# A change to a kernel

A Trainium2 kernel in Tile. Each change is traced through the code before it is run; then its result is given, and at the end why.

## The inputs

From the reference program:

~~~python
D_MODEL = 1024
BATCH = 1
SEQ = 1024
DEPTH = 1
D_MIX = D_MODEL
ATTN_HEADS = 8
ATTN_KV_HEADS = 2
ATTN_HEAD_DIM = 64
ATTN_GROUP = ATTN_HEADS // ATTN_KV_HEADS
WINDOW = 128
BLOCK = 128
N_BUCKETS = 32
MAX_DISTANCE = 128
GDN_HEADS = 4
GDN_HEAD_DIM = 128
CONV_K = 5
CHUNK = 64
N_DIR = 2
D_FF = 4 * D_MODEL
EPS = 1e-6
ATTN_Q = ATTN_HEADS * ATTN_HEAD_DIM
ATTN_KV = ATTN_KV_HEADS * ATTN_HEAD_DIM
GDN_W = GDN_HEADS * GDN_HEAD_DIM
D_IN = ATTN_Q + 2 * ATTN_KV + 4 * GDN_W + 2 * N_DIR * GDN_HEADS
SPLIT_POINTS = (ATTN_Q,
                ATTN_Q + ATTN_KV,
                ATTN_Q + 2 * ATTN_KV,
                ATTN_Q + 2 * ATTN_KV + 3 * GDN_W,
                ATTN_Q + 2 * ATTN_KV + 4 * GDN_W,
                ATTN_Q + 2 * ATTN_KV + 4 * GDN_W + N_DIR * GDN_HEADS)
kernel_name = "hymba_swa_gdn_relu2_encoder"
_drawn_inputs = setup_inputs
def setup_inputs(seed: int = 0) -> dict:
    key = jax.random.key(seed)
    ks = jax.random.split(key, 16)
    nrm = lambda k, shape, scale: jax.random.normal(k, shape, dtype=jnp.float32) * scale
    gain = lambda k, shape: 1.0 + 0.02 * jax.random.normal(k, shape, dtype=jnp.float32)
    dt = jnp.exp(jax.random.uniform(ks[7], (DEPTH, N_DIR, GDN_HEADS), minval=math.log(1e-3), maxval=math.log(1e-1)))
    return {
        "x": nrm(ks[0], (BATCH, SEQ, D_MODEL), 1.0),
        "norm_mix_w": gain(ks[1], (DEPTH, D_MODEL)),
        "w_in": nrm(ks[2], (DEPTH, D_MODEL, D_IN), D_MODEL ** -0.5),
        "rel_bias": nrm(ks[3], (N_BUCKETS, ATTN_HEADS), 0.5),
        "attn_sink": nrm(ks[4], (DEPTH, ATTN_HEADS), 1.0),
        "conv_w": nrm(ks[5], (DEPTH, CONV_K, 3 * GDN_W), CONV_K ** -0.5),
        "gdn_a_log": jnp.log(jax.random.uniform(ks[6], (DEPTH, N_DIR, GDN_HEADS), minval=1.0, maxval=16.0)),
        "gdn_dt_bias": dt + jnp.log(-jnp.expm1(-dt)),
        "gdn_norm_w": gain(ks[8], (DEPTH, GDN_HEAD_DIM)),
        "w_out": nrm(ks[9], (DEPTH, D_MIX, D_MODEL), D_MIX ** -0.5),
        "norm_ffn_w": gain(ks[10], (DEPTH, D_MODEL)),
        "w_ffn_in": nrm(ks[11], (DEPTH, D_MODEL, D_FF), D_MODEL ** -0.5),
        "w_ffn_out": nrm(ks[12], (DEPTH, D_FF, D_MODEL), D_FF ** -0.5),
        "norm_final_w": gain(ks[13], (D_MODEL,)),
    }
def setup_inputs(seed=0):
    import zlib
    import numpy as np
    out = dict(_drawn_inputs(seed))
    spreads = {}
    factors = {'norm_mix_w': 3.943,
     'attn_sink': 64.0,
     'gdn_norm_w': 6.504,
     'norm_ffn_w': 11.493,
     'norm_final_w': 20.031,
     'rel_bias': 3.047}
    for name, (base, spread) in spreads.items():
        noise = np.random.default_rng([zlib.crc32(name.encode()), seed]).standard_normal(out[name].shape)
        drawn = base * np.exp(spread * noise) if base else spread * noise
        out[name] = __import__('jax').numpy.asarray(drawn.astype(out[name].dtype))
    for name, factor in factors.items():
        out[name] = (out[name] * factor).astype(out[name].dtype)
    return out
~~~

## The kernel

This version passes the check below. Parts that the changes do not touch are left out, as marked.

~~~python
import itertools
import numpy as np
import concourse.bass as bass
import concourse.tile as tile
from concourse import mybir
from concourse.masks import make_identity
F32 = mybir.dt.float32
F32R = mybir.dt.float32r
BF16 = mybir.dt.bfloat16
AF = mybir.ActivationFunctionType
ALU = mybir.AluOpType
AX = mybir.AxisListType
P = 128
SEQ = 1024
D = 1024
NT = SEQ // P
NK = D // P
HALF = 512
GH = 4
DFF = 4096
EPS = 1e-6
WINDOW = 128
NBUCKETS = 32
MAXDIST = 128
NEG = -1e30
C_AQ, C_AK, C_AV = 0, 512, 640
C_GQ, C_GK, C_GV, C_Z, C_AB = 768, 1280, 1792, 2304, 2816
SECOND = ("P1", "P2", "P6", "P5", "P7", "P3", "P4")
SECOND_RIGHT = {"P1": "B11", "P2": "B21", "P6": "T2", "P5": "T1", "P7": "T3", "P3": "B22", "P4": "N4"}
def bucket_onehot():
# ... lines 31 to 42 left out
    return out
def weave(*streams):
    live = [[0.0, i, g, w] for i, (g, w) in enumerate(streams)]
    while live:
        s = min(live, key=lambda e: (e[0], e[1]))
        try:
            v = next(s[2])
            s[0] += v / s[3]
            yield v
        except StopIteration:
            live.remove(s)
def run(gen):
    for _ in gen:
        pass
def chain(*gens):
    for g in gens:
        yield from g
class Block:
    def __init__(self, tc, io):
        self.tc, self.nc, self.io = tc, tc.nc, io
        self.n = 0
    def name(self, tag):
        self.n += 1
        return f"{tag}_{self.n}"
    def buf(self, tag, bufs, shape, dt=F32):
        return self.pool.tile(list(shape), dt, name=self.name(tag), tag=tag, bufs=bufs)
    def pg(self, shape=(P, SEQ), dt=F32):
        return self.buf("pg", 28, shape, dt)
    def sc(self, shape=(P, SEQ), dt=F32):
        return self.buf("sc", 4, shape, dt)
    def wr(self, shape=(P, 4, 256), dt=F32):
        return self.buf("wr", 4, shape, dt)
    def wh(self, shape=(P, SEQ), dt=F32R):
        return self.buf("wh", 3, shape, dt)
    def wl(self, shape=(P, SEQ), dt=F32R):
        return self.buf("wl", 3, shape, dt)
    def pt(self, shape=(P, HALF), dt=F32):
        return self.buf("pt", 12, shape, dt)
    def small(self, shape, bufs=12, tag="sm", dt=F32):
        return self.few.tile(list(shape), dt, name=self.name(tag), tag=tag, bufs=bufs)
    def ps(self, tag, shape=(P, HALF)):
        return self.psum.tile(list(shape), F32, name=self.name(tag), tag=tag, bufs=4)
    def split(self, raw, h, l, eng=None):
        nc = self.nc
        nc.scalar.copy(out=h, in_=raw)
        (eng or nc.gpsimd).tensor_tensor(out=l, in0=raw, in1=h.bitcast(F32), op=ALU.subtract)
    def mm3(self, ps, wh, wl, xh, xl, first, last, onto=False):
        nc = self.nc
        nc.tensor.matmul(ps, wh, xh, start=first, stop=False, skip_group_check=onto)
        nc.tensor.matmul(ps, wh, xl, start=False, stop=False, skip_group_check=onto)
        nc.tensor.matmul(ps, wl, xh, start=False, stop=last, skip_group_check=onto)
    def setup(self):
        nc, io, c = self.nc, self.io, self.const
        t = lambda name, shape, dt=F32: c.tile(list(shape), dt, name=name)
# ... lines 97 to 104 left out
        nc.gpsimd.memset(self.nhalf_exp, -0.5)
        rows = self.sc((77, P))
        for r, src in ((0, io["conv_w"].rearrange("o k (c p) -> (o k c) p", p=P)),
                       (60, io["norm_mix_w"].rearrange("o (k p) -> (o k) p", p=P)),
                       (68, io["norm_ffn_w"].rearrange("o (k p) -> (o k) p", p=P)), (76, io["gdn_norm_w"])):
            nc.scalar.dma_start(out=rows[r:r + src.shape[0], :], in_=src)
        ps = self.ps("psB", (P, 77))
# ... lines 112 to 116 left out
    def setup2(self):
        nc, io, c = self.nc, self.io, self.const
        t = lambda name, shape, dt=F32: c.tile(list(shape), dt, name=name)
# ... lines 120 to 122 left out
        self.tri = []
        for d, (cm, step) in enumerate(((-1, 1), (1, -1))):
            u = t(f"tri{d}", (P, P))
            nc.gpsimd.affine_select(out=u, in_=ones, pattern=[[step, P]], compare_op=ALU.is_ge, fill=0.0,
                                    base=0, channel_multiplier=cm)
            self.tri.append(u)
        self.identb = t("identb", (P, P), BF16)
        nc.gpsimd.tensor_copy(out=self.identb, in_=self.ident)
        self.maskb = []
        for d in range(2):
            m = t(f"maskb{d}", (P, P), BF16)
            nc.gpsimd.tensor_scalar(out=m, in0=self.tri[d], scalar1=-1.0, scalar2=-NEG, op0=ALU.add, op1=ALU.mult)
            self.maskb.append(m)
        self.selb, self.zero = t("selb", (P, 16), BF16), t("zero", (P, 1))
        nc.gpsimd.memset(self.zero, 0.0)
# ... lines 138 to 146 left out
        self.ssk, self.irk, self.rk2 = (self.head.tile([P, GH, NT], F32, name=n) for n in ("ssk", "irk", "rk2"))
        self.ssq = t("ssq", (P, GH, NT))
    def rstd(self, ss, out):
        nc = self.nc
        nc.gpsimd.tensor_scalar(out=ss, in0=ss, scalar1=1.0 / D, scalar2=EPS, op0=ALU.mult, op1=ALU.add)
        nc.gpsimd.tensor_tensor(out=out, in0=ss, in1=self.nhalf_exp[:, :1], op=ALU.pow)
    def load_x(self, t):
        x = self.pg((P, D))
        self.nc.sync.dma_start(out=x, in_=self.io["x"][0, t * P:(t + 1) * P, :])
        return x
    def norm_rows(self, x, dst=None):
        nc = self.nc
        ss, rs = self.small((P, 1)), self.small((P, 1))
        xs = dst if dst is not None else x
        scr = self.pt((P, D), BF16)
        nc.scalar.activation(out=scr, in_=x, func=AF.Square, accum_out=ss)
        self.rstd(ss, rs)
        nc.vector.tensor_scalar(out=xs, in0=x, scalar1=rs, scalar2=None, op0=ALU.mult)
        return xs
    def transpose_row(self, row, i, ps, k):
        self.nc.tensor.transpose(ps[:, i * P:(i + 1) * P], row[:, k * P:(k + 1) * P], self.ident)
    def split_rows(self, ps, w, k, out):
        nc = self.nc
        t = self.pg((P, 2, HALF), F32R)
        nc.scalar.activation(out=t[:, 0], in_=ps, func=AF.Copy, scale=w[:, k:k + 1])
        nc.vector.scalar_tensor_tensor(out=t[:, 1], in0=ps, scalar=w[:, k:k + 1], in1=t[:, 0].bitcast(F32),
                                       op0=ALU.mult, op1=ALU.subtract)
        out.append(t)
    def transpose_split(self, rows, w, pstag, out):
        for k in range(NK):
            ps = self.ps(pstag)
            for i in range(4):
                self.transpose_row(rows[i], i, ps, k)
            self.split_rows(ps, w, k, out)
            yield 0.5
    def transpose_first(self, rows, w, out):
        ps = [self.ps("psA" if k < 4 else "psB") for k in range(NK)]
        for i in range(4):
            for k in range(NK):
                self.transpose_row(rows[i], i, ps[k], k)
        for k in range(NK):
            self.split_rows(ps[k], w, k, out)
    def load_w(self, srcs):
        raws = []
        for kh in range(2):
            raw = self.wr()
            for sl, ap in srcs(kh):
                self.nc.sync.dma_start(out=raw[:, :, sl], in_=ap)
            raws.append(raw)
        return raws
    def w_cols(self, w, c0, n):
        return lambda kh: [(slice(0, n), w[kh * 512:(kh + 1) * 512, c0:c0 + n].rearrange("(k p) c -> p k c", p=P))]
    def split_w(self, raws, view):
        h, l = self.wh((P, NK, P)), self.wl((P, NK, P))
        for kh in range(2):
            self.split(view(raws[kh]), h[:, 4 * kh:4 * kh + 4, :], l[:, 4 * kh:4 * kh + 4, :])
        return h, l
    def gemm(self, ws, xs, pstag):
        ps = self.ps(pstag)
        for k in range(NK):
            self.mm3(ps, ws[0][:, k, :], ws[1][:, k, :], xs[k][:, 0], xs[k][:, 1], k == 0, k == NK - 1)
        return ps
    def pair(self, raws, order=None):
        ws = []
        for half in range(2):
            for i in range(2):
                if half == 0:
                    ws.append(self.split_w(raws, lambda r: r[:, :, i * P:(i + 1) * P]))
                yield i, half, self.gemm(ws[i], self.xt[half], "psA")
    def load_ab(self):
        raw = self.wr((P, NK, 16))
        self.nc.sync.dma_start(out=raw, in_=self.io["w_in"][0, :, C_AB:C_AB + 16].rearrange("(k p) c -> p k c", p=P))
        return raw
    def proj_ab(self, raw):
        nc = self.nc
        wt = self.wh((P, 2, NK, 32))
        whl, whz = wt[:, 0], wt[:, 1]
        nc.scalar.copy(out=whl[:, :, 0:16], in_=raw)
        nc.gpsimd.tensor_tensor(out=whl[:, :, 16:32], in0=raw, in1=whl[:, :, 0:16].bitcast(F32), op=ALU.subtract)
        nc.vector.tensor_copy(out=whz[:, :, 0:16], in_=whl[:, :, 0:16].bitcast(F32))
        zero = self.small((P, NK * 16), bufs=1, tag="zab")
        nc.gpsimd.memset(zero, 0.0)
        nc.vector.tensor_copy(out=whz[:, :, 16:32], in_=zero.rearrange("p (k c) -> p k c", k=NK))
        ab = self.sc((32, SEQ))
        for half in range(2):
            ps = self.ps("psA")
            for k in range(NK):
                x = self.xt[half][k]
                nc.tensor.matmul(ps[:32, :], whl[:, k, :], x[:, 0], start=k == 0, stop=False)
                nc.tensor.matmul(ps[:32, :], whz[:, k, :], x[:, 1], start=False, stop=k == NK - 1)
            nc.vector.tensor_copy(out=ab[:, half * HALF:(half + 1) * HALF], in_=ps[:32, :])
            yield
        ps = self.ps("psB", (P, NT, 32))
# ... lines 240 to 245 left out
    def gates(self, ps):
        nc = self.nc
        c = self.const
        mk = lambda name: c.tile([P, NT, 8], F32, name=name)
        tmp = lambda: self.small((P, NT, 8), bufs=6, tag="gt")
        vt = nc.vector
        bc = lambda a: a.unsqueeze(1).to_broadcast([P, NT, 8])
        u, nb = tmp(), tmp()
        vt.tensor_tensor(out=u, in0=ps[:, :, 0:8], in1=bc(self.dtb), op=ALU.add)
# ... lines 255 to 277 left out
        for d in range(2):
            sl = slice(4 * d, 4 * d + 4)
            nc.tensor.matmul(gps[:, 0, :, sl], self.tri[d], g[:, :, sl], start=True, stop=True)
        nc.tensor.matmul(gps[:, 1], self.ones, g, start=True, stop=True)
        gc2 = self.small((P, NT, 8), bufs=1, tag="gc2")
        self.ngc, self.egc, self.negc, self.egl, self.ew = (mk(n) for n in ("ngc", "egc", "negc", "egl", "ew"))
# ... lines 284 to 287 left out
        nc.scalar.activation(out=self.egl, in_=gps[:, 1], func=AF.Exp)
        vt.tensor_tensor(out=self.ew, in0=gps[:, 1], in1=gc2, op=ALU.subtract)
        nc.scalar.activation(out=self.ew, in_=self.ew, func=AF.Exp)
        tp = self.ps("psB", (64, P))
        nc.tensor.transpose(tp, gc2.rearrange("p c x -> p (c x)"), self.ident)
        rr = self.sc((64, 2, P))
        part = self.small((64, 3, P), bufs=1, tag="gparts", dt=BF16)
        nc.scalar.copy(out=part[:, 0, :], in_=tp)
        vt.tensor_copy(out=rr[:, 0, :], in_=part[:, 0, :])
        vt.tensor_tensor(out=rr[:, 1, :], in0=tp, in1=rr[:, 0, :], op=ALU.subtract)
        vt.tensor_copy(out=part[:, 1, :], in_=rr[:, 1, :])
        vt.tensor_copy(out=rr[:, 0, :], in_=part[:, 1, :])
        vt.tensor_tensor(out=part[:, 2, :], in0=rr[:, 1, :], in1=rr[:, 0, :], op=ALU.subtract)
        self.grow = c.tile([P, GH, P], BF16, name="grow")
# ... lines 302 to 306 left out
    def conv_silu(self, ct, raw, out):
        nc = self.nc
        acc = self.sc((P, SEQ)) if out is None else out
        w = self.conv[:, ct, :]
        nc.vector.tensor_scalar(out=acc, in0=raw[:, 2:2 + SEQ], scalar1=w[:, 2:3], scalar2=None, op0=ALU.mult)
        for j in (0, 1, 3, 4):
            nc.vector.scalar_tensor_tensor(out=acc, in0=raw[:, j:j + SEQ], scalar=w[:, j:j + 1], in1=acc,
                                           op0=ALU.mult, op1=ALU.add)
        nc.scalar.activation(out=acc, in_=acc, func=AF.Silu)
        return acc
    def proj_conv(self, c0, kind, raws=None):
        nc = self.nc
        for p in range(2):
            if raws is None:
                raws = self.load_w(self.w_cols(self.io["w_in"][0], c0 + 256 * p, 256))
            bufs = []
            for i, half, ps in self.pair(raws):
                if half == 0:
                    raw = self.sc((P, SEQ + P))
                    nc.gpsimd.memset(raw[:, 0:2], 0.0)
                    nc.gpsimd.memset(raw[:, SEQ + 2:SEQ + 4], 0.0)
                    bufs.append(raw)
                raw = bufs[i]
                nc.scalar.copy(out=raw[:, 2 + half * HALF:2 + (half + 1) * HALF], in_=ps)
                yield 5.2
                if half == 1:
                    h = 2 * p + i
                    ct = {"q": 0, "k": 4, "v": 8}[kind] + h
                    out = None if kind == "v" else self.pg()
                    out = self.conv_silu(ct, raw, out)
                    getattr(self, "head_" + kind)(h, out)
            raws = None
    def transposed(self, src, half, tag="psB"):
        nc = self.nc
        ps = self.ps(tag, (P, 4, P))
        for i in range(4):
            o = half * HALF + i * P
            nc.tensor.transpose(ps[:, i, :], src[:, o:o + P], self.ident)
        return ps
    def sumsq(self, ps, dst):
        scr = self.small((P, P), bufs=2, tag="scr")
        for i in range(4):
            self.nc.scalar.activation(out=scr, in_=ps[:, i, :], func=AF.Square, accum_out=dst[:, i:i + 1])
# ... lines 350 to 353 left out
        for half in range(2):
# ... lines 355 to 367 left out
    def head_q(self, h, out):
        self.qT[h] = out
        self.nc.sync.dma_start(out=self.qtd[h], in_=out)
        for half in range(2):
            ps = self.transposed(out, half)
            self.sumsq(ps, self.ssq[:, h, 4 * half:4 * half + 4])
    def head_v(self, h, out):
        nc = self.nc
        for half in range(2):
            ps = self.transposed(out, half)
            v = self.pt((P, 4, P))
            sl = slice(4 * half, 4 * half + 4)
            nc.vector.tensor_tensor(out=v, in0=ps, in1=self.irk[:, h, sl].unsqueeze(2).to_broadcast([P, 4, P]), op=ALU.mult)
            nc.sync.dma_start(out=self.kvd[sl, :, 1, h, :].rearrange("c t d -> t c d"), in_=v)
    def proj_z(self):
        nc = self.nc
        for p in range(2):
            raws = self.load_w(self.w_cols(self.io["w_in"][0], C_Z + 256 * p, 256))
            for i, half, ps in self.pair(raws):
                z = self.pt()
                nc.scalar.activation(out=z, in_=ps, func=AF.Silu)
                nc.sync.dma_start(out=self.zd[2 * p + i, :, half * HALF:(half + 1) * HALF], in_=z)
                yield 5.2
    def proj_attn(self):
        nc = self.nc
        w = self.io["w_in"][0]
        raws = self.load_w(self.w_cols(w, C_AK, 256))
        lo, up = slice(0, 64), slice(64, 128)
        self.kh, self.kl = [self.pg(dt=F32R) for _ in range(2)], [self.pg(dt=F32R) for _ in range(2)]
        for v, o in enumerate((up, lo)):
            nc.vector.tensor_copy(out=self.kl[v][o, :], in_=self.zero[o, :].to_broadcast([64, SEQ]))
        self.va = self.pg((P, NT, P))
        for i, half, ps in self.pair(raws):
            tok = slice(half * HALF, (half + 1) * HALF)
            t = self.pt()
            nc.vector.tensor_copy(out=t, in_=ps)
            if i == 0:
                swap = self.pt()
                nc.sync.dma_start(out=swap[up, :], in_=t[lo, :])
                nc.sync.dma_start(out=swap[lo, :], in_=t[up, :])
                for v, (r, o) in enumerate(((lo, up), (up, lo))):
                    nc.scalar.copy(out=self.kh[v][r, tok], in_=t[r, :])
                    nc.scalar.copy(out=self.kh[v][o, tok], in_=swap[o, :])
                    nc.gpsimd.tensor_tensor(out=self.kl[v][r, tok], in0=t[r, :], in1=self.kh[v][r, tok].bitcast(F32),
                                            op=ALU.subtract)
            else:
                pv = self.transposed(t, 0)
                nc.vector.tensor_copy(out=self.va[:, 4 * half:4 * half + 4, :], in_=pv)
            yield 5.2
        for kv in range(2):
            raws = self.load_w(self.w_cols(w, C_AQ + 256 * kv, 256))
            for i, half, ps in self.pair(raws):
                q, qh = self.pt(), self.pt(dt=F32R)
                nc.vector.tensor_scalar(out=q, in0=ps, scalar1=0.125, scalar2=None, op0=ALU.mult)
                nc.scalar.copy(out=qh, in_=q)
                nc.gpsimd.tensor_tensor(out=q, in0=q, in1=qh.bitcast(F32), op=ALU.subtract)
                for part, t in enumerate((qh.bitcast(F32), q)):
                    o = 64 * (kv ^ part)
                    for g in range(2):
                        nc.sync.dma_start(out=self.qad[kv, 2 * i + g, o:o + 64, half * HALF:(half + 1) * HALF],
                                          in_=t[64 * g:64 * g + 64, :])
                if i == 1 and half == 0:
                    self.qs.append(self.query(0, kv))
                yield 5.2
    def bias_rows(self):
        nc = self.nc
        rb = self.small((NBUCKETS + 1, 8), bufs=1, tag="rb")
        nc.gpsimd.memset(rb[NBUCKETS:NBUCKETS + 1, :], 1.0)
        nc.sync.dma_start(out=rb[0:NBUCKETS, :], in_=self.io["rel_bias"])
        oh = self.pt((NBUCKETS + 1, 512))
        nc.sync.dma_start(out=oh, in_=self.io["onehot"])
        ps = self.ps("psB")
        nc.tensor.matmul(ps[:8, :], rb, oh, start=True, stop=True)
        row = self.pt((8, 512))
        nc.vector.tensor_copy(out=row, in_=ps[:8, :])
        nc.sync.dma_start(out=self.biasd, in_=row.unsqueeze(1).to_broadcast([8, 32, 512]))
    def bias_table(self):
        self.bias = []
        for b in range(4):
            t = self.pg((P, 2, 3 * P))
            for m in range(4):
                src = bass.AP(tensor=self.biasd.tensor,
                              offset=self.biasd.offset + 2 * b * 32 * 512 + P - 1 - 32 * m,
                              ap=[[511, 32], [32 * 512, 2], [1, 3 * P]])
                self.nc.sync.dma_start(out=t[32 * m:32 * m + 32], in_=src)
            self.bias.append(t)
    def attn_scores(self, n, kv, mx, q, mk):
        nc = self.nc
        lo, hi = max(n - 1, 0), min(n + 2, NT)
        width, boff = (hi - lo) * P, (lo - (n - 1)) * P
        tiles = []
        for gp in range(2):
            s = mk((P, 2, 3 * P))
            for i in range(2):
                g = 2 * gp + i
                head = 4 * kv + g
                ps = self.ps("psA")
                keys = slice(lo * P, hi * P)
                nc.tensor.matmul(ps[:, :width], q[:, g, :], self.kh[kv][:, keys], start=True, stop=False)
                nc.tensor.matmul(ps[:, :width], q[:, g, :], self.kl[kv][:, keys], start=False, stop=True)
                nc.vector.tensor_tensor_reduce(out=s[:, i, :width], in0=ps[:, :width],
                                               in1=self.bias[head // 2][:, head % 2, boff:boff + width],
                                               op0=ALU.add, op1=ALU.max, scale=1.0, scalar=-3e38,
                                               accum_out=mx[:, g:g + 1])
            tiles.append(s)
        nm, es, sm = (self.small((P, 4), tag="nm", bufs=12) for _ in range(3))
        ns = self.nsink[:, 4 * kv:4 * kv + 4]
        nc.vector.scalar_tensor_tensor(out=nm, in0=mx, scalar=-1.0, in1=ns, op0=ALU.mult, op1=ALU.min)
        nc.vector.tensor_tensor(out=es, in0=nm, in1=ns, op=ALU.subtract)
        nc.scalar.activation(out=es, in_=es, func=AF.Exp)
        for g in range(4):
            s = tiles[g // 2][:, g % 2, :width]
            nc.scalar.activation(out=s, in_=s, func=AF.Exp, bias=nm[:, g:g + 1], accum_out=sm[:, g:g + 1])
        nc.vector.tensor_tensor(out=sm, in0=sm, in1=es, op=ALU.add)
        nc.vector.reciprocal(out=sm, in_=sm)
        for g in range(4):
            s = tiles[g // 2][:, g % 2, :width]
            (nc.gpsimd if g == 3 else nc.vector).tensor_scalar(out=s, in0=s, scalar1=sm[:, g:g + 1], scalar2=None,
                                                               op0=ALU.mult)
        return tiles, list(range(lo, hi))
    def attn_transpose(self, tiles, kbs):
        nc = self.nc
        out = []
        for j in range(len(kbs)):
            ps = self.ps("psA", (P, 4, P))
            for g in range(4):
                nc.tensor.transpose(ps[:, g, :], tiles[g // 2][:, g % 2, j * P:(j + 1) * P], self.ident)
            pt = self.pt((P, 4, P))
            nc.scalar.copy(out=pt, in_=ps)
            out.append(pt)
        return out
    def attn_value(self, n, pts, kbs):
        nc = self.nc
        ps = self.ps("psA")
        last = len(kbs) - 1
        for j in range(last, -1, -1):
            for kv in (1, 0):
                nc.tensor.matmul(ps[64 * kv:64 * kv + 64, :], self.va[:, kbs[j], 64 * kv:64 * kv + 64],
                                 pts[kv][j].rearrange("p g q -> p (g q)"), start=j == last, stop=j == 0)
        o = self.pt()
        nc.vector.tensor_copy(out=o, in_=ps)
        nc.sync.dma_start(out=self.mad[n], in_=o)
    def query(self, n, kv):
        q = self.pt((P, 4, P), F32R)
        self.nc.gpsimd.dma_start(out=q, in_=self.qad[kv, :, :, n * P:(n + 1) * P].rearrange("g c t -> c g t").bitcast(F32R))
        return q
    def attention(self):
        steps = [(n, kv) for n in range(NT) for kv in range(2)]
        qs = self.qs
        open_, pts = [], []
        def close():
            n, kv, tiles, kbs = open_.pop(0)
            pts.append(self.attn_transpose(tiles, kbs))
            yield 1.3
            if kv == 1:
                self.attn_value(n, pts[:], kbs)
                pts.clear()
                yield 2.6
        for i, (n, kv) in enumerate(steps):
            mk = self.pg if i % 3 == 2 else self.wr
            open_.append((n, kv, *self.attn_scores(n, kv, self.small((P, 4), tag="nm", bufs=12), qs.pop(0), mk)))
            if i + 2 < len(steps):
                qs.append(self.query(*steps[i + 2]))
            yield 1.3
            if len(open_) > 2:
                yield from close()
        while open_:
            yield from close()
    def prep(self):
        nc = self.nc
        self.diag = [self.pg((P, 32, 32)) for _ in range(2)]
        for c in range(NT):
            sl = slice(c * P, (c + 1) * P)
            gg, kq = self.ps("psB", (P, GH, P)), self.ps("psB", (P, GH, P))
            for h in range(GH):
                nc.tensor.matmul(gg[:, h, :], self.kT[h][:, sl], self.kT[h][:, sl], start=True, stop=True)
            for h in range(GH):
                nc.tensor.matmul(kq[:, h, :], self.kT[h][:, sl], self.qT[h][:, sl], start=True, stop=True)
            for d in range(2):
                dec, at = self.pt((P, GH, P)), self.pt((P, GH, P))
                rows = self.ps("psB", (P, GH, P))
                i = 2 * c + d
                nc.tensor.matmul(rows, self.selb[:, i:i + 1].to_broadcast([P, P]), self.grow, start=True, stop=False)
                nc.tensor.matmul(rows, self.identb, self.maskb[d].unsqueeze(1).to_broadcast([P, GH, P]),
                                 start=False, stop=True)
                for h in range(GH):
                    i = 4 * d + h
                    nc.scalar.activation(out=dec[:, h, :], in_=rows[:, h, :], func=AF.Exp,
                                         bias=self.ngc[:, c, i:i + 1])
                for h in range(GH):
                    i = 4 * d + h
                    nc.vector.scalar_tensor_tensor(out=at[:, h, :], in0=dec[:, h, :],
                                                   scalar=self.cc[:, c, i:i + 1], in1=gg[:, h, :],
                                                   op0=ALU.mult, op1=ALU.mult)
                for q in range(4):
                    r = slice(32 * q, 32 * q + 32)
                    nc.scalar.copy(out=self.diag[d][r, :, 4 * c:4 * c + 4].rearrange("p i h -> p h i"),
                                   in_=at[r, :, r])
                nc.sync.dma_start(out=self.atd[c, :, d], in_=at)
                nc.vector.tensor_tensor(out=dec, in0=dec, in1=kq, op=ALU.mult)
                nc.sync.dma_start(out=self.pd[c, :, d], in_=dec)
                yield 1.5
    def eliminate(self, d):
        nc = self.nc
        mk = self.sc if d else self.pg
        m = mk((P, 32, 32))
        nc.vector.transpose(out=m.rearrange("p a b -> p (a b)"), in_=self.diag[d].rearrange("p a b -> p (a b)"))
        t = mk((P, 32, 32))
        tf = t.rearrange("p a b -> p (a b)")
        nc.gpsimd.memset(tf, 0.0)
        nc.gpsimd.memset(tf[:, 0:1024:33], 1.0)
        elim = self.pt((P, HALF))
        yield 1.1
        for k in (range(31) if d == 0 else range(31, 0, -1)):
            rr, xx = (slice(k + 1, 32), slice(0, k + 1)) if d == 0 else (slice(0, k), slice(k, 32))
            nr, nx = rr.stop - rr.start, xx.stop - xx.start
            tmp = elim[:, :nr * nx].rearrange("p (a b) -> p a b", a=nr)
            nc.vector.tensor_tensor(out=tmp, in0=m[:, rr, k:k + 1].to_broadcast([P, nr, nx]),
                                    in1=t[:, k:k + 1, xx].to_broadcast([P, nr, nx]), op=ALU.mult)
            nc.vector.tensor_tensor(out=t[:, rr, xx], in0=t[:, rr, xx], in1=tmp, op=ALU.subtract)
            yield 0.55
        self.tdiag[d] = t
    def diag_blocks(self, d):
        nc = self.nc
        mk = self.sc if d else self.pg
        a, b = mk((P, 32, 32)), mk((P, 32, 32))
        nc.vector.transpose(out=b.rearrange("p a b -> p (a b)"), in_=self.tdiag[d].rearrange("p a b -> p (a b)"))
        nc.vector.transpose(out=a, in_=self.tdiag[d].rearrange("p i x -> p x i"))
        self.ct[d], self.ctt[d] = a, b
        yield 2.4
    def invert(self, tt, steps):
        nc = self.nc
        blk = lambda q: slice(32 * q, 32 * q + 32)
        ct, ctt = self.ct, self.ctt
        pairs = (((0, 1), (2, 3)), ((1, 0), (3, 2)))
        sub = ((0, 1), (3, 2))
        lo, hi = slice(0, 64), slice(64, 128)
        ends = ((lo, hi), (hi, lo))
        flat = lambda a: a.rearrange("p c h x -> p (c h) x")
        for i in steps:
            ns = slice(8 * i, 8 * i + 8)
            at = []
            for d in range(2):
                a = self.pg((P, 2, GH, P))
                nc.sync.dma_start(out=a, in_=self.atd[2 * i:2 * i + 2, :, d].rearrange("c p h x -> p c h x"))
                at.append(flat(a))
                tt[d][i] = self.pg((P, 2, GH, P)) if d or i < 2 else (self.wl if i % 2 else self.wh)((P, 2, GH, P), F32)
                nc.gpsimd.memset(tt[d][i].rearrange("p c h x -> p (c h x)"), 0.0)
            t = [flat(tt[d][i]) for d in range(2)]
            for d in range(2):
                for q in range(4):
                    nc.scalar.copy(out=t[d][blk(q), :, blk(q)], in_=ctt[d][blk(q), :, ns].rearrange("p x n -> p n x"))
            px = self.ps("psB", (P, 8, 32))
            for n in range(8):
                for j in range(2):
                    for d in range(2):
                        s, e = pairs[d][j]
                        nc.tensor.matmul(px[blk(e), n, :], at[d][blk(s), n, blk(e)], ct[d][blk(s), :, 8 * i + n],
                                         start=True, stop=True)
            x32 = self.pt((P, 8, 32))
            nc.scalar.copy(out=x32, in_=px)
# ... lines 629 to 670 left out
    def scan(self, d, tt, between={}):
# ... lines 672 to 675 left out
        for step, c in enumerate(order):
# ... lines 677 to 694 left out
            def product(g, left, right):
                ps = self.ps("psB", (P, 2, P))
                for h in range(g.start, g.stop):
                    nc.tensor.matmul(ps[:, h - g.start, :], left(h), right[:, h, :], start=True, stop=True)
                return ps
            def heads(g):
                return [(h, h - g.start, 4 * d + h) for h in range(g.start, g.stop)]
            def col(a, g):
                return a[:, c, 4 * d + g.start:4 * d + g.stop].unsqueeze(2).to_broadcast([P, 2, P])
# ... lines 704 to 745 left out
            yield 2.6
    def load_wout(self, part, ks=range(4)):
        nc = self.nc
        w = self.io["w_out"][0]
# ... lines 750 to 763 left out
    def out_gemm(self, h, mh, ml, wo):
        nc = self.nc
        for nh in range(2):
            sl = slice(nh * HALF, (nh + 1) * HALF)
            ps = self.ps("psA")
            for j, k in enumerate((3, 0, 1, 2)):
                self.mm3(ps, mh[:, k, :], ml[:, k, :], wo[k][0][:, sl], wo[k][1][:, sl], j == 0, j == 3)
            nc.vector.tensor_tensor(out=h[:, sl], in0=h[:, sl], in1=ps, op=ALU.add)
            yield 2.6
    def out_attn(self):
        while len(self.wo[0]) < 4:
            yield 0.5
        for c in range(NT - 1, -1, -1):
            mix = self.wr((P, 4, P))
            self.nc.sync.dma_start(out=mix, in_=self.mad[c].rearrange("p (g q) -> p g q", g=4))
            mh, ml = self.pt((P, 4, P), F32R), self.pt((P, 4, P), F32R)
            self.split(mix, mh, ml)
            self.h[c] = self.load_x(c)
            yield from self.out_gemm(self.h[c], mh, ml, self.wo[0])
# ... lines 783 to 798 left out
        ps = self.ps("psA", (P, GH, P))
# ... lines 800 to 805 left out
    def out_all(self, chunks):
        while len(self.wo[1]) < 4:
            yield 0.5
        ready = []
        for n, c in enumerate(chunks):
            while c not in self.scanned:
                yield 0.5
            while len(ready) < 3 and n + len(ready) < len(chunks) and chunks[n + len(ready)] in self.scanned:
                ready.append(self.out_gdn(chunks[n + len(ready)]))
            yield from self.out_gemm(self.h[c], *ready.pop(0), self.wo[1])
            self.nc.sync.dma_start(out=self.hd[c], in_=self.h[c])
            self.summed.append(c)
            if c < 4 and len(self.rows) >= 4:
                self.norm_h(c)
    def norm_h(self, c):
        self.rows[c] = self.norm_rows(self.h[c], self.sc((P, D)) if c < 4 else None)
    def norm_half(self, half):
        for c in range(4 * half + 3, 4 * half - 1, -1):
            if c not in self.rows:
                self.norm_h(c)
    def token_block(self, rows, k):
        ps = self.ps("psB")
        for i in range(4):
            self.transpose_row(rows[i], i, ps, k)
        return ps
    def operand(self, name, raw, dve):
        t = self.pg((P, 2, HALF), F32R)
        self.nc.scalar.copy(out=t[:, 0], in_=raw)
        (self.nc.vector if dve else self.nc.gpsimd).tensor_tensor(out=t[:, 1], in0=raw, in1=t[:, 0].bitcast(F32),
                                                                  op=ALU.subtract)
        self.X[name].append(t)
# ... lines 837 to 887 left out
    def load_w1(self, g):
        return self.load_w(self.w_cols(self.io["w_ffn_in"][0], 256 * g, 256))
    PRODUCTS = {"P1": ("A11", "B11", "wh"), "P2": ("A12", "B21", "wl"), "P6": ("S2", "T2", "sc"),
                "P5": ("S1", "N1", "sc"), "P7": ("S3", "T3", "wh"), "P3": ("S4", "B22", "wl"),
                "P4": ("A22", "N4", "sc")}
    def columns(self, raws, early=0):
        nc, v = self.nc, self.nc.vector
        a = {f"A{i + 1}{kh + 1}": raws[kh][:, :, i * P:(i + 1) * P] for i in range(2) for kh in range(2)}
        ops = {}
        def take(*names):
            for p in names:
                src, _, tag = self.PRODUCTS[p]
                t = getattr(self, tag)((P, 2, 4, P), F32R)
                self.split(a[src], t[:, 0], t[:, 1])
                ops[p] = t
        a["S1"] = self.pt((P, 4, P))
        v.scalar_tensor_tensor(out=a["S1"], in0=a["A21"], scalar=-1.0, in1=a["A22"], op0=ALU.mult, op1=ALU.subtract)
        a["S3"] = a["A21"]
        v.tensor_tensor(out=a["S3"], in0=a["A11"], in1=a["A21"], op=ALU.subtract)
        if early:
            take("P7")
        if early == 2:
            a["S2"], a["S4"] = self.pt((P, 4, P)), self.pt((P, 4, P))
        else:
            take("P1", "P2")
            a["S2"], a["S4"] = a["A11"], a["A12"]
        v.scalar_tensor_tensor(out=a["S2"], in0=a["S1"], scalar=-1.0, in1=a["A11"], op0=ALU.mult, op1=ALU.subtract)
        v.tensor_tensor(out=a["S4"], in0=a["A12"], in1=a["S2"], op=ALU.subtract)
        if early:
            take("P3")
            return ops, take
        take("P6", "P5", "P7", "P3", "P4")
        return ops
    def product(self, ps, ops, p, first=True):
        x, o = self.X[self.PRODUCTS[p][1]], ops[p]
        for k in range(4):
            self.mm3(ps, o[:, 0, k], o[:, 1, k], x[k][:, 0], x[k][:, 1], first and k == 0, k == 3, not first)
    def add_to(self, in0, in1, out=None):
        out = in1 if out is None else out
        self.nc.vector.tensor_tensor(out=out, in0=in0, in1=in1, op=ALU.add)
        return out
    def copied(self, ps):
        t = self.pt()
        self.nc.scalar.copy(out=t, in_=ps)
        return t
    def act(self, c):
        self.nc.scalar.activation(out=c, in_=c, func=AF.Relu)
        self.nc.scalar.activation(out=c, in_=c, func=AF.Square)
        return c
    def keep(self, g, p, t):
        self.nc.scalar.dma_start(out=self.sd[g, SECOND.index(p)], in_=t)
    def early(self, ops):
        d, c = self.ps("psA"), self.ps("psA")
        self.product(d, ops, "P7")
        yield 2.8
        x7 = self.copied(d)
        self.product(c, ops, "P3")
        yield 2.8
        ops["early"] = d, c, x7
    def pair_products(self, g, ops, then={}):
# ... lines 948 to 988 left out
        self.keep(g, "P3", s4)
    def load_second(self, n, part):
        out = []
        for k in range(4):
            t = (self.wr if part == 0 else (self.wh, self.wl, self.sc, self.sc)[k])((P, 2, HALF), F32)
            f = (2 * (4 * n + k) + part) * P
            self.nc.sync.dma_start(out=t, in_=self.io["w_ffn_out"][0, f:f + P, :].rearrange("p (h c) -> p h c", h=2))
            out.append({f"B{part + 1}{h + 1}": t[:, h] for h in range(2)})
        return out
# ... lines 998 to 1022 left out
    def load_h(self, half, side):
        sl = slice(side * HALF, (side + 1) * HALF)
        for t in range(4 * half, 4 * half + 4):
            self.nc.sync.dma_start(out=self.h[t][:, sl], in_=self.hd[t][:, sl])
    def second_products(self, n, p, left, right, banks, last):
# ... lines 1028 to 1030 left out
        lo, hi = slice(0, HALF), slice(HALF, D)
        for i in range(4):
            ps = banks[bank, i] = self.ps(tag) if tag else banks[bank, i]
            tk = slice(i * P, (i + 1) * P)
            for k in range(4):
                self.mm3(ps, left[k][:, 0, tk], left[k][:, 1, tk], right[k][:, 0], right[k][:, 1],
                         tag is not None and k == 0, k == 3, tag is None)
            u2 = self.u2[i // 2][:, i % 2]
            if p == "P6" and n == 0:
                nc.scalar.copy(out=u2, in_=ps)
                continue
            dst = {"P1": self.h[i][:, lo], "P2": self.h[i][:, lo], "P6": u2, "P5": self.h[4 + i][:, hi],
                   "P7": self.h[4 + i][:, hi], "P3": self.h[i][:, hi], "P4": self.h[4 + i][:, lo]}[p]
            if p == "P4" and last and i == 3:
                self.finish_last(7, ps)
                continue
            nc.vector.tensor_tensor(out=dst, in0=dst, in1=ps, op=ALU.add)
            if last and p == "P6":
                for d in (self.h[i][:, hi], self.h[4 + i][:, hi], self.h[4 + i][:, lo]):
                    nc.gpsimd.tensor_tensor(out=d, in0=d, in1=u2, op=ALU.add)
            if last and p in ("P3", "P4"):
                self.finish(i if p == "P3" else 4 + i)
    def finish_last(self, t, ps):
        nc = self.nc
        lo, hi = slice(0, HALF), slice(HALF, D)
        h = self.h[t]
        ss, rs = self.small((P, 2)), self.small((P, 1))
        scr, hw, o = self.pt((P, HALF), BF16), [self.pt(), self.pt()], [self.pt(), self.pt()]
        nc.scalar.activation(out=scr, in_=h[:, hi], func=AF.Square, accum_out=ss[:, 1:2])
        nc.gpsimd.tensor_tensor(out=hw[1], in0=h[:, hi], in1=self.w_fin[:, hi], op=ALU.mult)
        nc.vector.tensor_tensor(out=h[:, lo], in0=h[:, lo], in1=ps, op=ALU.add)
        nc.scalar.activation(out=scr, in_=h[:, lo], func=AF.Square, accum_out=ss[:, 0:1])
        nc.vector.tensor_tensor(out=hw[0], in0=h[:, lo], in1=self.w_fin[:, lo], op=ALU.mult)
        nc.vector.tensor_tensor(out=ss[:, 0:1], in0=ss[:, 0:1], in1=ss[:, 1:2], op=ALU.add)
        self.rstd(ss[:, 0:1], rs)
        nc.scalar.activation(out=o[0], in_=hw[0], func=AF.Copy, scale=rs)
        nc.vector.tensor_scalar(out=o[1], in0=hw[1], scalar1=rs, scalar2=None, op0=ALU.mult)
        for i, sl in enumerate((lo, hi)):
            (nc.scalar, nc.sync)[i].dma_start(out=self.io["out"][0, t * P:(t + 1) * P, sl], in_=o[i])
    def finish(self, t):
        nc = self.nc
        ss, rs = self.small((P, 1)), self.small((P, 1))
        scr = self.pt((P, D), BF16)
        nc.scalar.activation(out=scr, in_=self.h[t], func=AF.Square, accum_out=ss)
        self.rstd(ss, rs)
        o = self.wr((P, D))
        nc.vector.scalar_tensor_tensor(out=o, in0=self.h[t], scalar=rs, in1=self.w_fin, op0=ALU.mult, op1=ALU.mult)
        nc.sync.dma_start(out=self.io["out"][0, t * P:(t + 1) * P, :], in_=o)
    def build(self):
        tc, nc = self.tc, self.nc
        with (
            tc.tile_pool(name="head", bufs=1) as self.head,
            tc.tile_pool(name="pool", bufs=1) as self.pool,
            tc.tile_pool(name="const", bufs=1) as self.const,
            tc.tile_pool(name="few", bufs=1) as self.few,
            tc.tile_pool(name="psum", bufs=1, space=bass.MemoryType.PSUM) as self.psum,
            tc.tile_pool(name="dram", bufs=1, space=bass.MemoryType.DRAM) as dram,
        ):
            d = lambda name, shape: dram.tile(list(shape), F32, name=name)
            self.biasd = d("biasd", (8, 32, 512))[:]
            self.hd, self.sd = d("hd", (NT, P, D))[:], d("sd", (DFF // 256, 7, P, HALF))[:]
            self.gcd = dram.tile([3, 64, P], BF16, name="gcd")[:]
            self.zd, self.mad = d("zd", (GH, P, SEQ))[:], d("mad", (NT, P, HALF))[:]
            self.qad = d("qad", (2, 4, P, SEQ))[:]
            self.ktd, self.qtd = d("ktd", (GH, P, SEQ))[:], d("qtd", (GH, P, SEQ))[:]
            self.kvd = d("kvd", (NT, P, 2, GH, P))[:]
            self.pd, self.atd = d("pd", (NT, P, 2, GH, P))[:], d("atd", (NT, P, 2, GH, P))[:]
            self.phases()
    def phases(self):
        nc = self.nc
        w = self.io["w_in"][0]
        self.setup()
        xs = [self.load_x(t) for t in range(4)]
        raw_ab = self.load_ab()
        raw_k = self.load_w(self.w_cols(w, C_GK, 256))
        xs += [self.load_x(t) for t in range(4, NT)]
        self.setup2()
        self.kT, self.qT, self.o, self.h = ([None] * NT for _ in range(4))
        self.xt = []
        ab, k = self.proj_ab(raw_ab), self.proj_conv(C_GK, "k", raw_k)
        for half in range(2):
            rows = [self.norm_rows(xs[4 * half + i]) for i in range(4)]
            self.xt.append([])
            if half == 0:
                self.transpose_first(rows, self.w_mix, self.xt[half])
                next(ab)
            else:
                run(weave((itertools.islice(k, 2), 10.4),
                          (self.transpose_split(rows, self.w_mix, "psB", self.xt[half]), 4.0)))
                next(ab)
        run(ab)
        run(k)
        run(self.proj_conv(C_GQ, "q"))
        self.sq2 = self.const.tile([P, GH, NT], F32, name="sq2")
        nc.vector.tensor_scalar(out=self.sq2, in0=self.ssq, scalar1=EPS, scalar2=float(P), op0=ALU.add, op1=ALU.mult)
        nc.vector.reciprocal(out=self.sq2, in_=self.sq2)
        self.tdiag = [None, None]
        self.bias_rows()
        tt = [[None] * 4, [None] * 4]
        self.ct, self.ctt = [None, None], [None, None]
        self.kc, self.qc = [None] * 4, [None] * 4
        self.qs = []
        self.wo, self.hnt, self.scanned, self.summed, self.rows = [{}, {}], [None, None], set(), [], {}
        run(weave((chain(self.proj_conv(C_GV, "v"), self.proj_z(), self.proj_attn()), 145.0),
                  (chain(self.prep(), self.eliminate(0), self.diag_blocks(0), self.eliminate(1), self.diag_blocks(1),
                         self.invert(tt, (0, 1))), 100.0)))
        self.bias_table()
        self.X = {n: [] for n in ("B11", "B21", "B22", "N1", "T2", "T3", "N4")}
        cols, rest = {}, {}
        def output():
            yield from self.attention()
            yield from self.out_attn()
            cols[0], rest[0] = self.columns(self.load_w1(0), 1)
            out = self.out_all(range(NT - 1, -1, -1))
            while len(self.summed) < 4:
                yield next(out)
            yield from weave((out, 20.0), (self.tokens_second(), 9.0))
        w_attn = {3: self.load_wout(0, (0,)), 5: self.load_wout(0, (1,)), 7: self.load_wout(0, (3,))}
        w_gdn = {1: self.load_wout(1, (0,)), 2: self.load_wout(1, (1, 2)), 4: self.load_wout(1, (3,))}
        run(weave((output(), 100.0),
                  (chain(self.invert(tt, (2, 3)), self.scan(0, tt[0], w_attn), self.load_wout(0, (2,)),
                         self.scan(1, tt[1], w_gdn)), 95.0)))
        ng = DFF // 256
        self.norm_half(0)
        cols[1], rest[1] = self.columns(self.load_w1(1), 2)
        run(weave((chain(self.early(cols[0]), self.early(cols[1])), 10.0), (self.tokens_first(), 12.0)))
        rest[0]("P6", "P5", "P4")
        steps = [(n, p) for n in range(ng // 4) for p in SECOND]
        ops, banks, w2 = {}, {}, {}
        def prepare(i):
            n, p = steps[i]
            if p == "P1" and n:
                w2[n] = self.load_second(n, 0)
                for a, b in zip(w2[n], self.load_second(n, 1)):
                    a.update(b)
            ops[i] = self.second_operands(n, w2[n], p)
        def after_p6():
            self.h[0:4] = [self.pg((P, D)) for _ in range(4)]
            self.load_h(0, 0)
            for a, b in zip(w2[0], self.load_second(0, 1)):
                a.update(b)
        def after_p3():
            self.h[4:8] = [self.pg((P, D)) for _ in range(4)]
            self.u2 = [self.pg((P, 2, HALF)) for _ in range(2)]
            prepare(1)
        for g in range(ng):
# ... lines 1177 to 1179 left out
            elif g + 1 < ng:
                cols[g + 1] = self.columns(self.load_w1(g + 1))
            else:
                w2[0] = self.load_second(0, 0)
                then = {"P2": lambda: prepare(0), "P6": after_p6, "P3": after_p3}
            self.pair_products(g, cols.pop(g), then)
        for i, (n, p) in enumerate(steps):
            if 0 < i and i + 1 < len(steps):
                prepare(i + 1)
            if 0 < i < 4:
                self.load_h(*((1, 1), (0, 1), (1, 0))[i - 1])
            last = n == ng // 4 - 1
            if last and p == "P1":
                self.w_fin = self.wl((P, D), F32)
                nc.sync.dma_start(out=self.w_fin, in_=self.io["norm_final_w"].unsqueeze(0).to_broadcast([P, D]))
            self.second_products(n, p, *ops.pop(i), banks, last)
_INS = ["x", "norm_mix_w", "w_in", "rel_bias", "attn_sink", "conv_w", "gdn_a_log", "gdn_dt_bias", "gdn_norm_w", "w_out",
        "norm_ffn_w", "w_ffn_in", "w_ffn_out", "norm_final_w"]
def kernel(**inputs):
    import concourse.bacc as bacc
    from concourse.bass_utils import run_bass_kernel_spmd
    nc = bacc.Bacc("TRN2", target_bir_lowering=False, num_devices=1)
    arrays = {f"in_{n}": np.ascontiguousarray(inputs[n]) for n in _INS}
    arrays["in_onehot"] = bucket_onehot()
    io = {n[3:]: nc.dram_tensor(n, a.shape, mybir.dt.from_np(a.dtype), kind="ExternalInput").ap()
          for n, a in arrays.items()}
    io["out"] = nc.dram_tensor("out", (1, SEQ, D), F32, kind="ExternalOutput").ap()
    with tile.TileContext(nc, schedule_with_timeline_sim=True) as tc:
        Block(tc, io).build()
    r = run_bass_kernel_spmd(nc, [arrays], core_ids=[0])
    return r.results[0]["out"]
~~~

## The check

Each version is built for the chip and then run in the instruction-level simulator with its race detector on. The run must end, and the outputs must be finite and agree with the reference within bounds. A version can fail by a data race, a semaphore race, a deadlock, NaN or inf, wrong values, a read of memory that it has not written, or a refusal by the build. The simulator fills memory that was never written with NaN and refuses most reads of bytes that still belong to an earlier tile. Tile gives a tile its slot at its first write; tiles of one tag take their slots in the order in which the code first writes them, while other ready work may be reordered; a deadlock over slots is found when the kernel is built.

## Change 1, to the kernel above

~~~diff
--- before.py
+++ after.py
@@ -196,8 +196,9 @@
         return raws
     def w_cols(self, w, c0, n):
         return lambda kh: [(slice(0, n), w[kh * 512:(kh + 1) * 512, c0:c0 + n].rearrange("(k p) c -> p k c", p=P))]
-    def split_w(self, raws, view):
-        h, l = self.wh((P, NK, P)), self.wl((P, NK, P))
+    def split_w(self, raws, view, tags=None):
+        hi, lo = tags or (self.wh, self.wl)
+        h, l = hi((P, NK, P), F32R), lo((P, NK, P), F32R)
         for kh in range(2):
             self.split(view(raws[kh]), h[:, 4 * kh:4 * kh + 4, :], l[:, 4 * kh:4 * kh + 4, :])
         return h, l
@@ -414,21 +415,33 @@
                 pv = self.transposed(t, 0)
                 nc.vector.tensor_copy(out=self.va[:, 4 * half:4 * half + 4, :], in_=pv)
             yield 5.2
+        self.qw = {}
         for kv in range(2):
             raws = self.load_w(self.w_cols(w, C_AQ + 256 * kv, 256))
-            for i, half, ps in self.pair(raws):
-                q, qh = self.pt(), self.pt(dt=F32R)
-                nc.vector.tensor_scalar(out=q, in0=ps, scalar1=0.125, scalar2=None, op0=ALU.mult)
-                nc.scalar.copy(out=qh, in_=q)
-                nc.gpsimd.tensor_tensor(out=q, in0=q, in1=qh.bitcast(F32), op=ALU.subtract)
-                for part, t in enumerate((qh.bitcast(F32), q)):
-                    o = 64 * (kv ^ part)
-                    for g in range(2):
-                        nc.sync.dma_start(out=self.qad[kv, 2 * i + g, o:o + 64, half * HALF:(half + 1) * HALF],
-                                          in_=t[64 * g:64 * g + 64, :])
-                if i == 1 and half == 0:
-                    self.qs.append(self.query(0, kv))
+            for i in range(2):
+                tags = (self.sc, self.sc) if kv and i else (self.wh, self.wl)
+                self.qw[kv, i] = self.split_w(raws, lambda r: r[:, :, i * P:(i + 1) * P], tags)
+                self.store_query(kv, i, 0)
                 yield 5.2
+            self.qs.append(self.query(0, kv))
+    def store_query(self, kv, i, half):
+        nc = self.nc
+        ps = self.gemm(self.qw[kv, i], self.xt[half], "psA")
+        q, qh = self.pt(), self.pt(dt=F32R)
+        nc.vector.tensor_scalar(out=q, in0=ps, scalar1=0.125, scalar2=None, op0=ALU.mult)
+        nc.scalar.copy(out=qh, in_=q)
+        nc.gpsimd.tensor_tensor(out=q, in0=q, in1=qh.bitcast(F32), op=ALU.subtract)
+        for part, t in enumerate((qh.bitcast(F32), q)):
+            o = 64 * (kv ^ part)
+            for g in range(2):
+                nc.sync.dma_start(out=self.qad[kv, 2 * i + g, o:o + 64, half * HALF:(half + 1) * HALF],
+                                  in_=t[64 * g:64 * g + 64, :])
+    def proj_late(self):
+        for kv in range(2):
+            for i in range(2):
+                self.store_query(kv, i, 1)
+                yield 5.2
+        self.late = True
     def bias_rows(self):
         nc = self.nc
         rb = self.small((NBUCKETS + 1, 8), bufs=1, tag="rb")
@@ -509,7 +522,7 @@
         nc.sync.dma_start(out=self.mad[n], in_=o)
     def query(self, n, kv):
         q = self.pt((P, 4, P), F32R)
-        self.nc.gpsimd.dma_start(out=q, in_=self.qad[kv, :, :, n * P:(n + 1) * P].rearrange("g c t -> c g t").bitcast(F32R))
+        self.nc.sync.dma_start(out=q, in_=self.qad[kv, :, :, n * P:(n + 1) * P].rearrange("g c t -> c g t").bitcast(F32R))
         return q
     def attention(self):
         steps = [(n, kv) for n in range(NT) for kv in range(2)]
@@ -527,6 +540,8 @@
             mk = self.pg if i % 3 == 2 else self.wr
             open_.append((n, kv, *self.attn_scores(n, kv, self.small((P, 4), tag="nm", bufs=12), qs.pop(0), mk)))
             if i + 2 < len(steps):
+                while steps[i + 2][0] * P >= HALF and not self.late:
+                    yield 0.5
                 qs.append(self.query(*steps[i + 2]))
             yield 1.3
             if len(open_) > 2:
@@ -1129,7 +1144,7 @@
         tt = [[None] * 4, [None] * 4]
         self.ct, self.ctt = [None, None], [None, None]
         self.kc, self.qc = [None] * 4, [None] * 4
-        self.qs = []
+        self.qs, self.late = [], False
         self.wo, self.hnt, self.scanned, self.summed, self.rows = [{}, {}], [None, None], set(), [], {}
         run(weave((chain(self.proj_conv(C_GV, "v"), self.proj_z(), self.proj_attn()), 145.0),
                   (chain(self.prep(), self.eliminate(0), self.diag_blocks(0), self.eliminate(1), self.diag_blocks(1),
@@ -1138,7 +1153,7 @@
         self.X = {n: [] for n in ("B11", "B21", "B22", "N1", "T2", "T3", "N4")}
         cols, rest = {}, {}
         def output():
-            yield from self.attention()
+            yield from weave((self.proj_late(), 30.0), (self.attention(), 20.0))
             yield from self.out_attn()
             cols[0], rest[0] = self.columns(self.load_w1(0), 1)
             out = self.out_all(range(NT - 1, -1, -1))
~~~

### Trace

1. The diff, hunk by hunk.
 - `split_w` gains `tags` and passes shape (128, 8, 128) and `F32R` explicitly; pool tags `wh`, `wl`, optionally `sc`.
 - `proj_attn` keeps four weight pairs in `self.qw` and computes only half 0 of the attention queries; `store_query` holds the old body, `proj_late` does half 1 and sets `self.late`. Touches `psA`, `pt`, `qad`, `xt[1]` and tags `wh`, `wl`, `sc`.
 - `query` moves its load from `nc.gpsimd.dma_start` to `nc.sync.dma_start`; the destination is a `pt` tile.
 - `attention` yields until `self.late` before asking for queries of the second half.
 - `phases` sets `self.late = False`.
 - `output` weaves `proj_late` (30.0) with `attention` (20.0).

2. Operands of `split_w`. `wh` and `wl` already default to `F32R`; `sc` defaults to `F32`, but the call passes `F32R` positionally as `dt`. The tile is 8 x 128 x 4 = 4096 bytes per partition, while `sc` already takes (P, SEQ + P), 4608 bytes. `split` writes `h` by ScalarE copy and `l` by GpSimd subtraction, SBUF to SBUF. The lambda's `i` is consumed inside the same trip. Legal, and the tag size does not grow.

3. Do the kept weights fit their slots? (0,0), (0,1) and (1,0) take three `wh` and three `wl`, exactly bufs=3. The K pair's tiles have their last reads in the earlier `pair(raws)` loop, so they can leave. Pair (1,1) takes two `sc`. In the first weave, eliminate(1) starts after 24 + 18.15 + 2.4 = 44.6 of 100 and takes `m`, `t` from `sc`; diag_blocks(1) takes `a`, `b` and ends near 65. The split for (1,1) comes after 119.6 of 145, ratio 0.82, when `m` and `t` have had their last reads. That gives `a`, `b`, and the pair: four of four.

4. Does invert(2) block on `wh`? `tt[0][2]` needs a fourth `wh` tile. The outer weave takes `output` first at a tie, and the inner one takes `proj_late` first, so `store_query(0, 0, 1)` and its eight k trips are traced before that memset. Those are the last reads of `qw[0, 0]`, which frees one `wh` and one `wl`; `tt[0][3]` then takes the `wl`. No cycle there.

5. Can `attention` read `qad` before it is stored? First trips: `query(0, kv)` follows `store_query(kv, 0, 0)` and `store_query(kv, 1, 0)`, which write heads 0 to 3 (2i + g) and both 64-row parts, columns 0 to 511. Middle trip: i = 6 asks for steps[8] = (4, 0), and 4 * 128 = 512, so the gate holds until all four late stores are traced. While it holds, each 0.5 advances attention's key in the inner weave, so `proj_late` gets its turn. Last request: i = 13 asks for (7, 1), columns 896 to 1023, written by late. Every column is written before it is requested, and Tile derives the waits from those accesses. The gate closes this question.

6. The operands handed to late gemms as `xs`: `xs[k][:, 0]` and `[:, 1]` from `self.xt[1]`. Their eight `pg` tiles now live into the second weave. Visible holders there are `xt[1]` 8, `kh` and `kl` 4, `va` 1, `ct[0]` and `ctt[0]` 2, `tt` of steps 0 and 1 4, `bias` 4: 23. invert(2) adds two `at` and `tt[1][2]`: 26. Attention step i = 2 adds two: 28 of 28. invert(3) could ask for another while late gemms are still to come, and an attention step waiting for `pg` holds four `psA` banks ahead of a late gemm.

7. Is that a deadlock? It depends on where invert's yields fall, and lines 629 to 670 are left out, so the interleaving cannot be formed. It remains a possible slot cycle, not a proven one.

8. The `query` hunk. The lines are `q = self.pt((P, 4, P), F32R)` and `self.nc.sync.dma_start(out=q, in_=...rearrange("g c t -> c g t").bitcast(F32R))`. Shapes: source [c, g, t] = 128 x 4 x 128, destination 128 x 4 x 128, last dim contiguous at 512 bytes. The descriptor count is about 512 over 16 engines, 32 each, far below 65,535. Shape is no obstacle.

9. Is the dtype legal on the new issuing engine? Both sides are nominally float32r, which looks like a plain copy. The Trainium skill's page "DMA: Bandwidth & Descriptors" states that a cast during DMA is for the software path from GpSimd only, that this is enforced at build time, and that a float32r source is read as float32, so a float32r destination always casts. Here the destination `q` is float32r, so the transfer counts as float32 to float32r. The `.bitcast(F32R)` on the source does not remove it, because that source is read as float32 anyway. The SP queue is hardware descriptor generation, which may not cast.

10. Do other SP or ACT loads have such a destination? `load_w` fills `wr` (F32), `load_x` an F32 `pg`, `load_second` passes F32 explicitly even for `wh` and `wl`, and invert's `at` is F32. In `store_query` the stored high part is `qh.bitcast(F32)` into an F32 DRAM tile, so no float32r destination. The old `query` was the one printed load into float32r, and the one printed DMA on `nc.gpsimd`. The suspicion stands. The first such call is `self.qs.append(self.query(0, kv))` with kv = 0, reached on every build.

11. Weighing. The illegal cast on the SP queue is certain and is met as the instruction is made, while the first weave is being traced. The possible `pg` and `psA` cycle belongs to slot allocation, done when the TileContext exits, and is less certain. Slot reuse of `wh`, `wl`, `sc` and the order on `qad` close. The forecast is that the build refuses the kernel at the float32r load in `query`.

Verdict before the run: the build refuses it (chance of passing: 4 in 100).

### Result

The version was refused by the build.

~~~text
ValueError: only gpsimd can initiate dmas that cast (dtypes that differ, or float32r to float32r), but attempted to cast in_=AP(tensor=Tile(name='qad_78', shape=VecI64([2, 4, 128, 1024]), dtype=dt.float32r, base_partition=0, manual_sbuf_range=None, manual_base_name=None, donated_from=None), offset=0, ap=[[1024, 128], [131072, 4], [1, 128]], const_val=None, runtime_checks=(), dep_tracking_offset=None) to out=AP(tensor=Tile(name='pt_395_2948', shape=VecI64([128, 4, 128]), dtype=dt.float32r, base_partition=0, manual_sbuf_range=None, manual_base_name=None, donated_from=None), offset=0, ap=[[512, 128], [128, 4], [1, 128]], const_val=None, runtime_checks=(), dep_tracking_offset=None)
  line 49, in weave: v = next(s[2])
  line 59, in chain: yield from g
  line 426, in proj_attn: self.qs.append(self.query(0, kv))
  line 525, in query: self.nc.sync.dma_start(out=q, in_=self.qad[kv, :, :, n * P:(n + 1) * P].rearrange("g c t -> c g t").bitcast(F32R))
~~~

## Why change 1 failed

Another version passed the same check. Against the failing version:

~~~diff
--- before.py
+++ after.py
@@ -522,7 +522,7 @@
         nc.sync.dma_start(out=self.mad[n], in_=o)
     def query(self, n, kv):
         q = self.pt((P, 4, P), F32R)
-        self.nc.sync.dma_start(out=q, in_=self.qad[kv, :, :, n * P:(n + 1) * P].rearrange("g c t -> c g t").bitcast(F32R))
+        self.nc.sync.dma_start(out=q.bitcast(F32), in_=self.qad[kv, :, :, n * P:(n + 1) * P].rearrange("g c t -> c g t"))
         return q
     def attention(self):
         steps = [(n, kv) for n in range(NT) for kv in range(2)]
~~~

The rule comes from the message, and the Trainium skill's page "DMA: Bandwidth & Descriptors" agrees: only gpsimd may start a DMA that casts, and float32r to float32r counts as a cast. The change turned `self.nc.gpsimd.dma_start(out=q, ...)` in `query` into `self.nc.sync.dma_start(out=q, ...)` and kept both float32r ends: `q = self.pt((P, 4, P), F32R)` and the source's `.bitcast(F32R)`. In the passing kernel the same two dtypes stood on the gpsimd queue, which may cast; that protected them.

The first call is `self.qs.append(self.query(0, kv))` with kv = 0, traced in the first weave. The message prints that transfer: source ap [[1024, 128], [131072, 4], [1, 128]] and destination [[512, 128], [128, 4], [1, 128]], both float32r.

The repair writes `out=q.bitcast(F32)` and drops the source's `.bitcast(F32R)`, so both ends are float32 and the transfer is a plain copy, legal on sync. This cures the refusal. The check passed, so the values stay within its bounds. The high part arrives as bytes that `nc.scalar.copy(out=qh, in_=q)` already made float32r. The low part `q`, a float32 difference, now enters the float32r tile without a conversion on the way; how a chip's matmul treats those bits is not run.

On a chip. The build refuses this version, so no program exists and nothing reaches a chip.

The trace in hindsight. The forecast was right, by the right cause. Step 9 decided it: the float32r destination always casts, and sync may not cast. Step 10 correctly found `query` the one printed load into float32r and the one printed DMA on gpsimd.

Recounted: 4096 and 4608 bytes, 44.6 of 100, 119.6 of 145, 512 descriptors, 23 and 26 `pg` tiles all hold.

Steps 6 and 7 rested on the left-out lines of `invert` and left a slot cycle possible. The passing version keeps the same weave and tags and builds, so that doubt is settled: no such cycle. The slot reuse of steps 3 and 4 and the order on `qad` in step 5 are settled likewise.

To carry over. When a DMA moves from the gpsimd queue to sync or scalar, check the dtype of both ends as the call names them: float32r to float32r counts as a cast there, even though the two dtypes are equal.
